# A change to a kernel

A Trainium2 kernel in Tile for eight cores. Each change is traced through the code before it is run; then its result is given, and at the end why.

## The inputs

From the reference program:

~~~python
D_MODEL = 1024
BATCH = 1
SEQ = 2048
DEPTH = 1
MIX_WIDTH = D_MODEL
ATT_WIDTH = MIX_WIDTH // 2
RWKV_WIDTH = MIX_WIDTH - ATT_WIDTH
HD_ATT = 64
H_ATT = ATT_WIDTH // HD_ATT
HD_RWKV = 64
H_RWKV = RWKV_WIDTH // HD_RWKV
Q_LORA = 256
KV_LATENT = 128
IDX_HEADS = 8
IDX_DIM = 64
TOPK_MAX = 256
Q_BLOCK = 128
NUM_BUCKETS = 32
MAX_DISTANCE = 128
DECAY_LORA = 64
AAA_LORA = 64
GATE_LORA = 160
GN_EPS = 64e-5
ATT_COLS = Q_LORA + KV_LATENT + IDX_DIM + IDX_HEADS
RWKV_COLS = 3 * RWKV_WIDTH + DECAY_LORA + AAA_LORA + GATE_LORA
IN_COLS = ATT_COLS + RWKV_COLS
D_FF = -(-8 * D_MODEL // 768) * 256
NORM_EPS = 1e-6
kernel_name = "hybrid_dsa_rwkv7_sandwich_adaln"
~~~

The reference program's inputs, by name, type and shape, before any split over the cores:

~~~text
x: bfloat16 [1, 2048, 1024]
c: bfloat16 [1, 1024]
rel_bias: bfloat16 [32, 8]
ada_w: bfloat16 [1, 1024, 6144]
ada_b: bfloat16 [1, 6144]
mix_pre_norm: bfloat16 [1, 1024]
mix_post_norm: bfloat16 [1, 1024]
ffn_pre_norm: bfloat16 [1, 1024]
ffn_post_norm: bfloat16 [1, 1024]
w_in: bfloat16 [1, 1024, 2280]
q_norm: bfloat16 [1, 256]
w_uq: bfloat16 [1, 256, 8, 64]
w_idx_q: bfloat16 [1, 256, 8, 64]
kv_norm: bfloat16 [1, 128]
idx_k_norm: bfloat16 [1, 64]
w_uk: bfloat16 [1, 8, 128, 64]
w_uv: bfloat16 [1, 8, 128, 64]
mu_shift: bfloat16 [1, 1824]
w0: bfloat16 [1, 512]
w_decay_up: bfloat16 [1, 64, 512]
a0: bfloat16 [1, 512]
w_aaa_up: bfloat16 [1, 64, 512]
w_gate_up: bfloat16 [1, 160, 512]
k_k: bfloat16 [1, 512]
k_a: bfloat16 [1, 512]
r_k: bfloat16 [1, 8, 64]
ln_x_gain: bfloat16 [1, 512]
ln_x_bias: bfloat16 [1, 512]
w_out: bfloat16 [1, 1024, 1024]
w_ffn_gate: bfloat16 [1, 1024, 2816]
w_ffn_up: bfloat16 [1, 1024, 2816]
w_ffn_down: bfloat16 [1, 2816, 1024]
~~~

## The kernel

This version passes the check below. Parts that the changes do not touch are left out, as marked.

~~~python
import contextlib
import ml_dtypes
import numpy as np
import concourse.bass as bass
import concourse.tile as tile
from concourse import mybir
from concourse.libnrt import PhysicalAddress, get_dma_mask_from_physical, logical_to_physical_core_id
from concourse.kernels.custom_comms.mesh import tile_mesh_allgather_device, tile_mesh_alltoall_device
F32 = mybir.dt.float32
BF = mybir.dt.bfloat16
FH = mybir.dt.float16
FR = mybir.dt.float32r
AF = mybir.ActivationFunctionType
OP = mybir.AluOpType
AX = mybir.AxisListType
GROUPS = [list(range(8))]
ALL8 = ("core_a", "core_b", "hbm")
NBIS = 13
DFF = 2816
NFT = DFF // 128
def input_shard_spec():
    return {"ada_w": (None, None, ALL8), "ada_b": (None, ALL8)}
def _t5_bucket(rel):
    nf = np.maximum(rel, 1).astype(np.float32)
    large = 16 + (np.log(nf / np.float32(16)) / np.float32(np.log(8.0)) * np.float32(16)).astype(np.int32)
    return np.where(rel < 16, rel, np.minimum(large, 31))
def _consts():
# ... lines 28 to 38 left out
    D = np.zeros((128, 8, 128))
# ... lines 40 to 43 left out
    E = np.zeros((128, 16))
    E[p, p % 16] = 1
    cols["E"] = E
    F = np.zeros((128, 8))
# ... lines 48 to 63 left out
class Arena:
    def __init__(self, pool, base, size):
        self.pool, self.cur, self.end, self.tags = pool, base, base + size, {}
    def __call__(self, shape, dt, name, tag=None, bufs=1, size=0):
        tag = tag or name
        if tag not in self.tags:
            n = mybir.dt.size(dt)
            for d in shape[1:]:
                n *= d
            n = max(size, (n + 31) // 32 * 32)
            self.tags[tag] = self.cur, bufs
            self.cur += n * bufs
            assert self.cur <= self.end, (name, self.cur, self.end)
        off, bufs = self.tags[tag]
        return self.pool.tile(shape, dt, name=name, tag=tag, bufs=bufs, offset=off)
def kernel(tc, ins, outs):
    with contextlib.ExitStack() as es:
        _kernel(tc, ins, outs, es)
def _kernel(tc, ins, outs, es):
    nc = tc.nc
    pid = nc.sync.partition_id()
    V, S, G, PE = nc.vector, nc.scalar, nc.gpsimd, nc.tensor
    dma = nc.sync.dma_start
    def mm(out, lhsT, rhs, start, stop):
        PE.matmul(out, lhsT, rhs, start=start, stop=stop, skip_group_check=True)
# ... lines 89 to 108 left out
    KB = 1024
# ... lines 110 to 134 left out
    PSB = {"ps": (0, 4), "wide": (0, 2), "acc": (8192, 1), "tp": (10240, 1), "r": (12288, 2), "acc2": (12288, 1), "tp2": (14336, 1)}
    def ps(tag="ps", dt=F32):
        off, bufs = PSB[tag]
        n = (512 if dt == F32 else 1024) * (2 if tag == "wide" else 1)
        return pp.tile([128, n], dt, name="ps_" + tag, tag=tag, bufs=bufs, offset=off)
# ... lines 140 to 196 left out
    def K(name):
        a, n = coff[name]
        return kb[:, a:a + n]
# ... lines 200 to 210 left out
    def rsqrt(out, in_):
        n = 1
        for d in in_.shape[1:]:
            n *= d
        G.tensor_tensor(out, in_, nhalf[:in_.shape[0], :n], op=OP.pow)
    def C(name, i=0, n=1):
        part, o = pos[name]
        return cv[:, 128 * part + o + i:128 * part + o + i + n]
    def row_stat(src, npart, ncol, inv_n, eps, out, tag):
        junk = cp([128, 1024], BF, "junk", bufs=1)
        S.activation(junk[:npart, :ncol], src, AF.Square, accum_out=out)
        V.tensor_scalar(out, out, inv_n, eps, op0=OP.mult, op1=OP.add)
        rsqrt(out, out)
    def rst(tag="rs", bufs=4):
        return cp([128, 1], F32, tag, bufs=bufs)
    def norm_x(xt, tag):
        rs = rst(tag, 1)
        row_stat(xt, 128, 1024, 1.0 / 1024, 1e-6, rs[:], tag)
        xn = qsB([128, 1024], F32, "xn" + tag)
        V.tensor_scalar(xn[:], xt, rs[:], None, op0=OP.mult)
        return xn
# ... lines 232 to 279 left out
    def load_cv(part):
        pst2 = ps("tp", BF)
        PE.transpose(pst2[:, :128], vrow[part][:], identb)
        V.tensor_copy(cv[:, 128 * part:128 * part + 128], pst2[:, :128])
        if part == 0:
            V.tensor_copy(cvb[:], pst2[:, :16])
# ... lines 286 to 473 left out
    def bcast_rows(col, nm):
        o = cp([128, 1024], BF, nm)
        for q in range(2):
            p = ps()
            for k in range(4):
                dg = cp([128, 128], FH, "dg", bufs=2)
                V.tensor_scalar(dg[:], identb, col[:, 4 * q + k:4 * q + k + 1], None, op0=OP.mult)
                mm(p[:, 128 * k:128 * k + 128], K("ones"), dg[:], True, True)
            S.copy(o[:, 512 * q:512 * q + 512], p[:])
        return o
    gmv = bcast_rows(g_m, "gmv")
    gfv = bcast_rows(g_f, "gfv")
    def proj(i, m):
        p = ps("r")
        for kt in range(8):
            mm(p[:m, 0:257], wrk[:, kt, 128 * i:128 * i + m], hc_hi[:, kt, :], kt == 0, kt == 7)
        return p
    omu = cp([128, 15], F32, "omu")
    V.tensor_scalar(omu[:], C("mu_shift", 0, 15), -1.0, 1.0, op0=OP.mult, op1=OP.add)
    def shifted(i, m, out):
        p = proj(i, m)
        s1 = ew([128, 257], F32, "s1", bufs=1)
        S.activation(s1[:m], p[:m, 0:257], AF.Copy, scale=C("mu_shift", i)[:m])
        V.scalar_tensor_tensor(out, p[:m, 1:257], omu[:m, i:i + 1], s1[:m, 0:256], op0=OP.mult, op1=OP.add)
# ... lines 498 to 512 left out
    GC = cp([128, 4, 4], F32, "GC")
# ... lines 514 to 519 left out
    CD = -0.5 * float(np.exp(-0.5))
# ... lines 521 to 525 left out
    L = rkB(A4, F32, "L")
# ... lines 527 to 561 left out
    G.tensor_tensor(f2(lp), f2(L), f2(ld), op=OP.subtract)
# ... lines 563 to 585 left out
    G.tensor_tensor(c4(Bh), c4(Btl), gcb, op=OP.mult)
    G.tensor_tensor(c4(Kh), c4(Kt), gcb, op=OP.mult)
    for a in range(4):
        V.tensor_scalar(rkk[:, a, :], r_[:, a, :], C("r_k", a), None, op0=OP.mult)
    G.tensor_tensor(f2(rkk), f2(rkk), f2(k2), op=OP.mult)
# ... lines 591 to 608 left out
    PQ = rkP([64, 4, 8, 128], BF, "PQ")
    DG = cr([128, 2, 8, 64], BF, "DG")
# ... lines 611 to 620 left out
    def v4(p):
        return p[:].rearrange("p (a n) -> p a n", a=4)
    P4 = [128, 4, 128]
    grp = {}
    def chunk_group(cpi, par):
# ... lines 626 to 630 left out
        def four(f):
            p = ps(ptag)
            for a in range(4):
                f(p[:, 128 * a:128 * a + 128], a)
            return p
        def masked(lh, rh, mask, dst):
            p = four(lambda o, a: mm(o, sl(lh, a), sl(rh, a), True, True))
            V.tensor_tensor(dst[:], v4(p), K(mask).unsqueeze(1).to_broadcast(P4), op=OP.mult)
            return dst
        gi = 2 * cpi + par
        NT = masked(Btl, At, "mup", cr(P4, BF, "NT0", bufs=2))
        N = cr(P4, BF, "N0", bufs=2)
# ... lines 643 to 647 left out
        X = crx(P4, BF, f"X{cpi}", bufs=4)
# ... lines 649 to 654 left out
        for k in range(6):
# ... lines 656 to 661 left out
            X = Xn
            if k < 5:
# ... lines 664 to 666 left out
                if k < 4:
# ... lines 668 to 670 left out
                    N = Nn
                NT = NTn
# ... lines 673 to 689 left out
        FT = rkC([64, 4, 128], BF, f"FT{gi}")
# ... lines 691 to 696 left out
    def chunk_pair(cpi):
        gens = [chunk_group(cpi, par) for par in range(2)]
        while gens:
            for g in list(gens):
                if next(g, 1):
                    gens.remove(g)
# ... lines 703 to 722 left out
    def keyaps(base, k0, n):
        r = []
        k = k0
        while k < k0 + n:
            if k % 256 == 0 and k0 + n - k >= 256:
                m = (k0 + n - k) // 256
                r.append((k - k0, 256 * m, kvg[:, k // 256:k // 256 + m, base:base + 256]))
                k += 256 * m
            else:
                r.append((k - k0, 128, kvg[:, k // 256, base + k % 256:base + k % 256 + 128]))
                k += 128
        return r
# ... lines 735 to 737 left out
    def idx_scores(t):
# ... lines 739 to 757 left out
        B = Bs[:, t:t + 1]
# ... lines 759 to 763 left out
    def bisect(t):
        ZE, ZS = 1e-26, 2.0 ** -88
# ... lines 766 to 770 left out
        B = Bs[:, t:t + 1]
        stp = cp([128, 32], F32, f"stp{t}")
        def junk():
            return scA([128, 2048], BF, "cjunk1", tag="cjunk") if t else bj0([128, 1024], BF, "cjunk0")
        def count():
            jk = junk()
            if t:
                jka = scA([128, 2048], BF, "cjunk2", tag="sc2")
                S.activation(jka[:, :na], score[t][:, nd:], AF.Sign, bias=tt_[:], scale=-1.0, accum_out=sgn[:])
            V.tensor_scalar(jk[:, :nd], score[t][:, :nd], tt_[:], 0.0, op0=OP.is_ge, op1=OP.add, accum_out=cnt[:])
            if t:
                V.scalar_tensor_tensor(cnt[:], cnt[:], 2.0, sgn[:], op0=OP.mult, op1=OP.subtract)
# ... lines 783 to 839 left out
    XB = cs([64, 8, 128], BF, "XB", bufs=2)
    G.memset(XB[:, :, 64:128], 0.0)
    G.tensor_copy(XB[:, :, 0:64], ident32[0:64, 0:64].unsqueeze(1).to_broadcast([64, 8, 64]))
    for c in range(4):
# ... lines 844 to 851 left out
        XB = XBn
# ... lines 853 to 881 left out
        for h in range(8):
            a, par = h // 2, h % 2
            X, RbT, RkT, FT = grp[cpi, par]
            mm(p[:, 64 * h:64 * h + 64], RkT[:, a, :], tokV[:, cpi, a, 64 * par:64 * par + 64], True, False)
            mm(p[:, 64 * h:64 * h + 64], RbT[:, a, :], X[:, a, 64:128], False, False)
            for e in range(2):
                mm(p[64 * e:64 * e + 64, 64 * h:64 * h + 64], FT[:, a, 64 * e:64 * e + 64], Sc[:, 2 * cpi + e, 64 * h:64 * h + 64], False, e == 1)
        pys.append(p)
    for cpi in range(2):
        p = pys[cpi]
        p8 = p[:].rearrange("p (h i) -> p h i", h=8)
        mean = cp([128, 8], F32, "gmean", bufs=2)
        V.tensor_reduce(mean[:], p8, axis=AX.X, op=OP.add, negate=True)
        V.tensor_scalar(mean[:], mean[:], 1.0 / 64, None, op0=OP.mult)
        yc = cs([128, 8, 64], F32, "yc", tag="stg")
        V.tensor_tensor(yc[:], p8, mean[:].unsqueeze(2).to_broadcast([128, 8, 64]), op=OP.add)
        sq = cs([128, 8, 64], F32, "sq", tag="Sall")
        S.activation(sq[:], yc[:], AF.Square)
        va = cp([128, 8], F32, "gva", bufs=2)
        V.tensor_reduce(va[:], sq[:], axis=AX.X, op=OP.add)
        V.tensor_scalar(va[:], va[:], 1.0 / 64, 64e-5, op0=OP.mult, op1=OP.add)
        rsqrt(va[:], va[:])
        yn = cs([128, 8, 64], FH, "yn", tag="XB")
        V.tensor_tensor(yn[:], yc[:], va[:].unsqueeze(2).to_broadcast([128, 8, 64]), op=OP.mult)
        pt = ps("r", FH)
        for a in range(4):
            PE.transpose(pt[:, 128 * a:128 * a + 128], yn[:, 2 * a:2 * a + 2, :].rearrange("p h i -> p (h i)"), ident16[:])
        y = cs([128, 4, 128], FH, "y", tag="st_my")
        for a in range(4):
            S.activation(y[:, a, :], pt[:, 128 * a:128 * a + 128], AF.Identity, bias=C("ln_x_bias", a), scale=C("ln_x_gain", a))
        V.tensor_tensor(y[:], y[:], bv[:, :, 128 * cpi:128 * cpi + 128], op=OP.add)
        V.tensor_tensor(yr_my[:, :, :, 16 * cpi:16 * cpi + 16].rearrange("p s a m -> p a m s"), y[:].rearrange("p a (m s) -> p a m s", s=8), gT[:, :, 128 * cpi:128 * cpi + 128].rearrange("p a (m s) -> p a m s", s=8), op=OP.mult)
    yrT = cp([128, 8, 4, 32], BF, "yrT")
    tile_mesh_alltoall_device(tc, yrT[:].rearrange("p s a m -> p s (a m)"), yr_my[:].rearrange("p s a m -> p s (a m)"), replica_groups=GROUPS)
    yrc = attw([128, 4, 256], BF, "yrc")
    G.tensor_copy(yrc[:].rearrange("p a (s m) -> p a s m", s=8), yrT[:].rearrange("p s a m -> p a s m"))
    oT = attw([128, 8, 256], FH, "oT")
    yT = attw([128, 4, 256], BF, "yT")
    osbs = []
    def attention(t, j):
        nb = 8 * t + j + 1
        n = 128 * nb
        nu = t + 1
        nms = cp([128, 2], F32, "nms", bufs=3)
        sms = cp([128, 2], F32, "sms", bufs=3)
        sfx = ""
        ops = ps("acc" + sfx)
        for un in range(nu):
            k0 = 1024 * un
            nk = min(1024, n - k0)
            p = ps("wide")
            for c0 in range(0, nk, 512):
                w = min(512, nk - c0)
                for o, ww, ap in keyaps(0, k0 + c0, w):
                    mm(p[:, c0 + o:c0 + o + ww], qaT[:, t, j, :], ap, o == 0, False)
                b0 = max(n - 256, k0 + c0, 0)
                b1 = k0 + c0 + w
                if b1 > b0:
                    mm(p[:, b0 - k0:b1 - k0], ident16[:], Bt[:, b0 - (n - 256):b1 - (n - 256)], False, False)
                mm(p[:, c0:c0 + w], K("R")[:, 128 * j:128 * j + 128], maskn[t][:, k0 + c0:k0 + c0 + w], False, True)
            V.tensor_reduce(nms[:, un:un + 1], p[:, 0:nk], axis=AX.X, op=OP.max, negate=True)
            pr = wk2([128, 1024], FH, "pr", bufs=3)
            S.activation(pr[:, 0:nk], p[:, 0:nk], AF.Exp, bias=nms[:, un:un + 1], accum_out=sms[:, un:un + 1])
            pt = ps("tp" + sfx, FH)
            for b in range(nk // 128):
                PE.transpose(pt[:, 128 * b:128 * b + 128], pr[:, 128 * b:128 * b + 128], ident16[:])
            pT = wk2([128, 1024], FH, "pT", bufs=3)
            if (2 * j + un) % 3:
                V.tensor_copy(pT[:, 0:nk], pt[:, 0:nk])
            else:
                S.copy(pT[:, 0:nk], pt[:, 0:nk])
            for b in range(nk // 128):
                kb_ = k0 // 128 + b
                mm(ops[:, 128 * un:128 * un + 128], pT[:, 128 * b:128 * b + 128], kvg[:, kb_ // 2, 256 + 128 * (kb_ % 2):384 + 128 * (kb_ % 2)], un == 0 and b == 0, b == nk // 128 - 1)
        osb = cp([128, 128], FH, "osb", bufs=6)
        osbs.append(osb)
        wn = cp([128, 2], F32, "wn", bufs=3)
        if nu == 1:
            V.reciprocal(wn[:, 0:1], sms[:, 0:1])
            V.tensor_scalar(osb[:], ops[:, 0:128], wn[:, 0:1], None, op0=OP.mult)
        else:
            nm = cp([128, 1], F32, "nm", bufs=3)
            V.tensor_reduce(nm[:], nms[:], axis=AX.X, op=OP.min)
            S.activation(wn[:], nms[:], AF.Exp, bias=nm[:], scale=-1.0)
            V.tensor_tensor(sms[:], sms[:], wn[:], op=OP.mult)
            V.tensor_reduce(nm[:], sms[:], axis=AX.X, op=OP.add)
            V.reciprocal(nm[:], nm[:])
            V.tensor_scalar(wn[:], wn[:], nm[:], None, op0=OP.mult)
            o0 = cp([128, 128], F32, "o0", bufs=2)
            S.activation(o0[:], ops[:, 0:128], AF.Copy, scale=wn[:, 0:1])
            V.scalar_tensor_tensor(osb[:], ops[:, 128:256], wn[:, 1:2], o0[:], op0=OP.mult, op1=OP.add)
        if j % 4 == 3:
            pt = ps("tp" + sfx, FH)
            for q in range(4):
                PE.transpose(pt[:, 128 * q:128 * q + 128], osbs[q][:], ident16[:])
            S.activation(oT[:, :, 128 * t + 16 * j - 48:128 * t + 16 * j + 16].rearrange("p h (q i) -> p h q i", q=4), pt[:, 0:512].rearrange("p (q h i) -> p h q i", q=4, h=8), AF.Copy, scale=C("kv_norm"))
            del osbs[:]
    def out_heads(t):
        for a in range(4):
            p = ps()
            for e in range(2):
                mm(p[64 * e:64 * e + 64, 0:128], wuv[:, 2 * a + e, :], oT[:, 2 * a + e, 128 * t:128 * t + 128], True, True)
            S.copy(yT[:, a, 128 * t:128 * t + 128], p[:, 0:128])
    for j in range(8):
        attention(0, j)
    out_heads(0)
    x1 = fwA([128, 2, 1024], F32, "x1")
    hfT = fwA([128, 8, 256], FH, "hfT")
    wo = ins["w_out"][0].rearrange("(k p) c -> p k c", p=128)
    wots = []
    for k in range(0, 8, 2):
        wot = fwX([128, 2, 1024], BF, "wot", bufs=4)
        dma(out=wot[:], in_=wo[:, k:k + 2, :])
        wots.append(wot)
    def post(pq, resid, gv, out):
        ss = cp([128, 2], F32, "ss2", bufs=2)
        junk = cp([128, 1024], BF, "junk", bufs=1)
        for q in range(2):
            S.activation(junk[:, 0:512], pq[q][:], AF.Square, accum_out=ss[:, q:q + 1])
        tmps = [fwA([128, 512], F32, "tmp", bufs=2) for q in range(2)]
        for q in range(2):
            V.tensor_tensor(tmps[q][:], pq[q][:], gv[:, 512 * q:512 * q + 512], op=OP.mult)
        V.tensor_tensor(ss[:, 0:1], ss[:, 0:1], ss[:, 1:2], op=OP.add)
        V.tensor_scalar(ss[:, 0:1], ss[:, 0:1], 1.0 / 1024, 1e-6, op0=OP.mult, op1=OP.add)
        r = rst("rsp", 2)
        rsqrt(r[:], ss[:, 0:1])
        for q in range(2):
            V.scalar_tensor_tensor(out[:, 512 * q:512 * q + 512], tmps[q][:], r[:], resid[:, 512 * q:512 * q + 512], op0=OP.mult, op1=OP.add)
    def mix_out(t):
        ptag = "ps" if t else "r"
        pmx = [ps(ptag), ps(ptag)]
        for k in range(8):
            l = yT[:, k, 128 * t:128 * t + 128] if k < 4 else yrc[:, k - 4, 128 * t:128 * t + 128]
            for q in range(2):
                mm(pmx[q][:], l, wots[k // 2][:, k % 2, 512 * q:512 * q + 512], k == 0, k == 7)
        post(pmx, xi[:, t, :], gmv, x1[:, t, :])
        rs = rst("rsx", 2)
        row_stat(x1[:, t, :], 128, 1024, 1.0 / 1024, 1e-6, rs[:], "rsx")
        xn = fwA([128, 1024], FH, "x1n")
        V.tensor_scalar(xn[:], x1[:, t, :], rs[:], None, op0=OP.mult)
        p = ps(ptag, FH)
        for k in range(8):
            PE.transpose(p[:, 128 * k:128 * k + 128], xn[:, 128 * k:128 * k + 128], ident16[:])
        for k in range(8):
            if k % 2:
                V.tensor_scalar(hfT[:, k, 128 * t:128 * t + 128], p[:, 128 * k:128 * k + 128], s_f[:, k:k + 1], modv[:, 24 + k:25 + k], op0=OP.mult, op1=OP.add)
            else:
                S.activation(hfT[:, k, 128 * t:128 * t + 128], p[:, 128 * k:128 * k + 128], AF.Identity, scale=s_f[:, k:k + 1], bias=modv[:, 24 + k:25 + k])
    mix_out(0)
    wgv = ins["w_ffn_gate"][0].rearrange("(k p) c -> p k c", p=128)
    wuv_ = ins["w_ffn_up"][0].rearrange("(k p) c -> p k c", p=128)
    wdv = ins["w_ffn_down"][0].rearrange("(k p) c -> p k c", p=128)
    actT = fwD([128, NFT, 256], FH, "actT")
    wts = []
    def after_yr(T):
        G.tensor_copy(T, yrT[0:1, 7, 0, 0:8])
    for f in range(0, NFT, 2):
        wg2 = fwW([128, 8, 256], BF, "wg2", tag="ws", bufs=10)
        if f < 10:
            after_yr(wg2[0:1, 0, 0:8])
        dma(out=wg2[:], in_=wgv[:, :, 128 * f:128 * f + 256])
        wu2 = fwW([128, 8, 256], BF, "wu2", tag="ws", bufs=10)
        if f < 10:
            after_yr(wu2[0:1, 0, 0:8])
        dma(out=wu2[:], in_=wuv_[:, :, 128 * f:128 * f + 256])
        wd2 = fwD([128, 2, 1024], BF, "wd2", tag="wd2", bufs=11)
        after_yr(wd2[0:1, 0, 0:8])
        G.dma_start(out=wd2[:], in_=wdv[:, f:f + 2, :])
        wts.append((wg2, wu2, wd2))
    def gate_up(f, c0, nc_, ptag="ps"):
        wg2, wu2, wd2 = wts[f // 2]
        e = f % 2
        p = ps(ptag)
        for kt in range(8):
            mm(p[:, 0:nc_], wg2[:, kt, 128 * e:128 * e + 128], hfT[:, kt, c0:c0 + nc_], kt == 0, kt == 7)
        for kt in range(8):
            mm(p[:, 256:256 + nc_], wu2[:, kt, 128 * e:128 * e + 128], hfT[:, kt, c0:c0 + nc_], False, kt == 7)
        sl_ = fwA([128, 256], F32, "sl_", bufs=3)
        S.activation(sl_[:, :nc_], p[:, 0:nc_], AF.Tanh, scale=0.5)
        V.scalar_tensor_tensor(sl_[:, :nc_], sl_[:, :nc_], 1.0, p[:, 0:nc_], op0=OP.add, op1=OP.mult)
        V.scalar_tensor_tensor(actT[:, f, c0:c0 + nc_], sl_[:, :nc_], 0.5, p[:, 256:256 + nc_], op0=OP.mult, op1=OP.mult)
    def down(f, t, pf):
        for q in range(2):
            mm(pf[q][:], actT[:, f, 128 * t:128 * t + 128], wts[f // 2][2][:, f % 2, 512 * q:512 * q + 512], f == 0, f == NFT - 1)
    attention(1, 0)
    attention(1, 1)
    attention(1, 2)
    attention(1, 3)
    attention(1, 4)
    attention(1, 5)
    attention(1, 6)
    attention(1, 7)
    NF0 = 10
    NFL = NFT - 10
    for f in range(NF0):
        gate_up(f, 0, 128, "r")
    out_heads(1)
    mix_out(1)
    pf0 = [ps("acc"), ps("tp")]
    for f in range(NF0):
        gate_up(f, 128, 128)
        down(f, 0, pf0)
    for f in range(NF0, NFL):
        gate_up(f, 0, 256)
        down(f, 0, pf0)
    for f in range(NFL, NFT):
        gate_up(f, 0, 128)
        down(f, 0, pf0)
    og = [[fwO([128, 8, 512], BF, "og00"), fwO([128, 8, 512], BF, "og01")], [fwO([128, 8, 512], BF, "og10"), fwP([128, 8, 512], BF, "og11")]]
    for q in range(2):
        G.memset(og[1][q][:], 0.0)
    ob0 = fwA([128, 1024], BF, "ob0", tag="x1n")
    post(pf0, x1[:, 0, :], gfv, ob0[:])
    for f in range(NFL, NFT):
        gate_up(f, 128, 128)
    pf1 = [ps("r"), ps("r")]
    for q in range(2):
        for f in range(NFT):
            mm(pf1[q][:], actT[:, f, 128:256], wts[f // 2][2][:, f % 2, 512 * q:512 * q + 512], f == 0, f == NFT - 1)
    ov = outs[0].rearrange("o (t q r) d -> q t (o r) d", t=2, r=8)
    def broadcast(t, ob):
        with tc.collective(replica_groups=GROUPS, shared_outs=[og[t][0][:], og[t][1][:]], sems=2) as cc:
            for q in range(2):
                cc.remote_dma_broadcast_einops(og[t][q][:], ob[:, 512 * q:512 * q + 512], remote_sem=cc.sems[q], repeat="R p f -> S p R f")
            for q in range(2):
                cc.wait_inc(cc.sems[q], 16, acquire=[og[t][q][:]])
    def send_to_root(t, ob):
        with tc.collective(replica_groups=GROUPS, shared_outs=[og[t][0][:], og[t][1][:]], sems=2) as cc:
            for arm in tc.SwitchCoreId([mybir.EngineType.Pool], n=256):
                rank = arm.logical % 8
                phys = [logical_to_physical_core_id(arm.logical - rank + r, arm.node_id_4, trn_type="TRN2") for r in range(8)]
                masks = [get_dma_mask_from_physical(p, phys[0]) for p in phys]
                root = PhysicalAddress.from_phys(phys[0], node_id=arm.node_id_4)
                for q in range(2):
                    cc.remote_dma(og[t][q][:, rank, :], ob[:, 512 * q:512 * q + 512], remote_sem=cc.sems[q], pid=root.pnc, routing_id=root.rid, dma_engine_mask=masks[rank])
                if rank == 0:
                    for q in range(2):
                        cc.wait_inc(cc.sems[q], sum(bin(m).count("1") for m in masks), acquire=[og[t][q][:]])
    broadcast(0, ob0)
    for q in range(2):
        dma(out=ov[:, 0, :, 512 * q:512 * q + 512], in_=og[0][q][:])
    ob1 = fwA([128, 1024], BF, "ob1", tag="x1n")
    post(pf1, x1[:, 1, :], gfv, ob1[:])
    send_to_root(1, ob1)
    for q in range(2):
        dma(out=ov[:, 1, :, 512 * q:512 * q + 512], in_=og[1][q][:])
~~~

## The check

Each version is built for the chip and then run in the instruction-level simulator with its race detector on. The run must end, and the outputs must be finite and agree with the reference within bounds. A version can fail by a data race, a semaphore race, a deadlock, NaN or inf, wrong values, a read of memory that it has not written, or a refusal by the build. The simulator fills memory that was never written with NaN and refuses most reads of bytes that still belong to an earlier tile. Tile gives a tile its slot at its first write; tiles of one tag take their slots in the order in which the code first writes them, while other ready work may be reordered; a deadlock over slots is found when the kernel is built.

## Change 1, to the kernel above

~~~diff
--- before.py
+++ after.py
@@ -1079,8 +1079,9 @@
     mix_out(1)
     pf0 = [ps("acc"), ps("tp")]
     for f in range(NF0):
+        down(f, 0, pf0)
+    for f in range(NF0):
         gate_up(f, 128, 128)
-        down(f, 0, pf0)
     for f in range(NF0, NFL):
         gate_up(f, 0, 256)
         down(f, 0, pf0)
@@ -1089,6 +1090,7 @@
         down(f, 0, pf0)
     og = [[fwO([128, 8, 512], BF, "og00"), fwO([128, 8, 512], BF, "og01")], [fwO([128, 8, 512], BF, "og10"), fwP([128, 8, 512], BF, "og11")]]
     for q in range(2):
+        G.tensor_copy(og[1][q][0:1, 0, 0:8], hfT[0:1, 0, 248:256])
         G.memset(og[1][q][:], 0.0)
     ob0 = fwA([128, 1024], BF, "ob0", tag="x1n")
     post(pf0, x1[:, 0, :], gfv, ob0[:])
~~~

### Trace

1. The diff, in order.
   - Hunk 1: the loop over `range(NF0)` that ran `gate_up(f, 128, 128)` then `down(f, 0, pf0)` becomes two loops, all ten `down` first. It touches `actT[:, 0:10, 0:256]`, `pf0` (tags `acc` at 8192, `tp` at 10240), tag `ps` (0 to 8191), `wg2`/`wu2` (tag `ws`, 10 slots) and `wd2` (11 slots).
   - Hunk 2: before each `G.memset(og[1][q][:], 0.0)` comes `G.tensor_copy(og[1][q][0:1, 0, 0:8], hfT[0:1, 0, 248:256])`.

2. Does `down` now read `actT` before it is written? `down(f, 0, pf0)` reads `actT[:, f, 0:128]`. The writer is `gate_up(f, 0, 128, "r")` for f = 0..9, traced before `out_heads(1)`. The removed neighbour `gate_up(f, 128, 128)` writes columns 128..255 only. At f = 0, 5 and 9 every byte read has its writer earlier in program order. At f = 10, `gate_up(10, 0, 256)` still precedes `down(10, ...)`.

3. Accumulation in `pf0`: start is `f == 0`, stop is `f == NFT - 1` = 21. The order of f stays 0..9, 10..11, 12..21, one matmul per f and q, 22 in each bank. The Trainium skill on PSUM says that a first matmul clears written-bits over its whole 2 KiB bank in the quadrants written. `pf0[0]` is the bank at 8192 and `pf0[1]` the one at 10240. The `ps` tiles opened by `gate_up` lie in the banks at 0, 2048, 4096 and 6144, so none of their starts touches a partial sum.

4. Within `gate_up` the gate half starts the bank at kt = 0 and the up half passes False at column 256 of it. With `c0 = 128`, gate fills columns 0..127 and up 256..383. Up columns have clear bits after the start and overwrite first. The function is unedited, and no `down` writes that bank.

5. Can the new order close a cycle over slots? Tag `ws` has 10 slots: pairs f = 0, 2, 4, 6, 8 give ten tiles. The tile for f = 10 needs `wg2` of f = 0, last read by `gate_up(1, 128, 128)`. That call now follows ten `down` calls. Those need `wd2` of f = 0..8 and `actT`; all 11 `wd2` tiles have their own slots, filled by `G.dma_start` on the Pool queue, while the `ws` loads go through `nc.sync`. No `down` for f < 10 needs a `ws` tile numbered ten or more, so the release is later but reachable.

6. Slots of `acc` and `tp`: one each. The last earlier users are in `attention(1, 7)`: `ops`, read into `osb`, and the j % 4 == 3 transposes, read by the activation into `oT`. Both come before `out_heads(1)`, hence before `down(0, 0, pf0)`. `mix_out(1)` uses tag `ps`. After `gate_up(., "r")` the `r` tiles wait only for their own readers.

7. Hunk 2, operands. Source `[1, 8]` fp16 in SBUF, destination `[1, 8]` bf16 in SBUF; GpSimd touches no PSUM here. Both start at partition 0. Source bytes 496..511 of row 0 of `hfT` are 2-byte aligned and in bounds, as the free size is 256.

8. Are those `hfT` bytes written? `mix_out(1)` with k = 0 takes the `S.activation` branch into `hfT[:, 0, 128:256]`, which covers 248..255, before this point in the code. `hfT` is also read later by `gate_up(f, 128, 128)` for f = 12..21, so its tile is still live and `og` cannot have displaced it.

9. Copy then memset on the same bytes: the Trainium skill's GPSIMD page warns that successive Pool instructions are no barrier between cores. Partition 0 belongs to core 0 in both, and Tile records the write-after-write on one tile. The memset covers all of `[128, 8, 512]`, so the eight copied values do not survive. The copy becomes the first write of `og10` and `og11`, at the same program point as the memset was.

10. Could waiting for `hfT` wedge the Pool queue? `mix_out(1)` needs Pool for `rsqrt` in `post` and `row_stat`. Those are traced before the copy and are its ancestors, so a dependency-respecting order puts them ahead. `rsqrt` of `post(pf0, ...)` comes after and needs nothing from `og`.

11. Remote writes: `send_to_root` lists both `og[1]` tiles in `shared_outs`, traced after the memset, so the peers' writes depend on readiness that includes it. Rank 0 still waits for the full mask count before its output DMA; other ranks send out zeros. `broadcast(0, ob0)` touches only `og[0]`. No increment or wait is altered.

12. Weighing: the arithmetic is unchanged and every moved read has its earlier writer. The riskiest new access is the Pool read of `hfT[0:1, 0, 248:256]`, closed by the k = 0 activation in `mix_out(1)`. The residual risk is the arena placement of `fwO` and `fwP`, left out here, though the first write keeps its place. The forecast is a pass.

Verdict before the run: it passes the check (chance of passing: 92 in 100).

### Result

The version passed the check.

## Why change 1 passed

A near version read memory that it had not written, or went out of bounds:

~~~text
concourse.bass_interp.WorkerFailure: Worker process crashed during simulation: 2 (exit code 1), 3 (exit code 1), 4 (exit code 1), 5 (exit code 1), 6 (exit code 1)
Worker 2 raised RuntimeError: Attempt to read data for sbuf tensor og10_4516 (id: 647) accessed memory that's potentially conflicting with
- maskn1_1616 (line 78, id: 248)
- yrc_2807 (line 78, id: 426)
- oT_2809 (line 78, 
~~~

From that version to this one:

~~~diff
--- before.py
+++ after.py
@@ -1090,4 +1090,7 @@
         down(f, 0, pf0)
     og = [[fwO([128, 8, 512], BF, "og00"), fwO([128, 8, 512], BF, "og01")], [fwO([128, 8, 512], BF, "og10"), fwP([128, 8, 512], BF, "og11")]]
+    for q in range(2):
+        G.tensor_copy(og[1][q][0:1, 0, 0:8], hfT[0:1, 0, 248:256])
+        G.memset(og[1][q][:], 0.0)
     ob0 = fwA([128, 1024], BF, "ob0", tag="x1n")
     post(pf0, x1[:, 0, :], gfv, ob0[:])
~~~

The place that could most easily break is `og[1]`. Every rank ends with `dma(out=ov[:, 1, :, 512 * q:512 * q + 512], in_=og[1][q][:])`, which reads the whole tile, yet `send_to_root` writes it only on the root, through `cc.remote_dma(og[t][q][:, rank, :], ...)`. The `wait_inc` with `acquire=` stands under `if rank == 0`, and it only declares a count; it writes nothing. On the other seven ranks the only write that covers all of those bytes is `G.memset(og[1][q][:], 0.0)`; the copy before it covers eight elements of row 0.

The near version lacks both the copy and the memset. Its message says that workers 2 to 6 crashed, and gives for worker 2 a read of `og10` whose bytes still conflicted with `maskn1`, `yrc` and `oT`, earlier tenants of that space. The only local reader of `og10` in the printed code is the final `dma`. The one-row copy is now the first write of `og10`, so it gives the tile its slot, and it waits for `hfT[0:1, 0, 248:256]`, written in `mix_out(1)`; the memset gives the tile its contents. The copied eight values are overwritten by the memset.

The moved `down` loop is sound: its `actT[:, f, 0:128]` comes from `gate_up(f, 0, 128, "r")`, and each `pf0` bank still gets 22 matmuls in the same order.

On a chip. No chip run of this version is shown, and a pass in the simulator leaves that open.

The trace in hindsight. The forecast was right. Step 11 came nearest to the deciding point, with "other ranks send out zeros", and step 9 established that the memset covers all of `[128, 8, 512]`; neither said that without it seven ranks would read bytes of earlier tiles. Steps 2, 3 and 5 recount correctly: ten `down` calls on written columns, 22 matmuls per bank, ten `ws` and eleven `wd2` slots. Step 5's claim of no slot cycle is settled by the result. Step 12 named the `hfT` read as riskiest, though its writer is plain; the weightier access is the output read of `og[1]`. The arena placement of `fwO` and `fwP` rested on left-out lines and the run settles it for the checker.

To carry over. When a collective fills a buffer on one rank only but every rank later reads it, check that each other rank has a local write covering every byte read, and that removing or moving an apparently redundant memset keeps that write.
